# A change to a kernel

A Trainium2 kernel in Tile. Each change is traced through the code before it is run; then its result is given, and at the end why.

## The inputs

From the reference program:

~~~python
D_MODEL = 1024
BATCH = 1
SEQ = 512
DEPTH = 2
GRID_W = 64
CTX_LEN = 256
D_CONV = 512
CONV_K = 31
D_SSD = 512
SSD_HEADDIM = 64
SSD_HEADS = D_SSD // SSD_HEADDIM
SSD_GROUPS = 2
SSD_STATE = 128
SSD_CONV_K = 5
SSD_CHUNK = 128
D_BC = SSD_GROUPS * SSD_STATE
D_XBC = D_SSD + 2 * D_BC
D_MIX = D_CONV + D_SSD
D_IN = 2 * D_CONV + D_SSD + D_XBC + 2 * SSD_HEADS
MOE_GROUPS = 4
MOE_PER_GROUP = 4
N_EXPERTS = MOE_GROUPS * MOE_PER_GROUP
MOE_TOPK = 2
EXPERT_FF = 256
RMS_EPS = 1e-6
LN_EPS = 1e-5
kernel_name = "hymba_conformer_ssd_hmoe_prefix_dit"
_drawn_inputs = setup_inputs
def setup_inputs(seed: int = 0) -> dict:
    key = jax.random.key(seed)
    ks = iter(jax.random.split(key, 40))
    f32 = jnp.float32
    def nrm(shape, scale):
        return scale * jax.random.normal(next(ks), shape, f32)
    def gain(shape):
        return 1.0 + nrm(shape, 0.02)
    dt0 = jnp.exp(jax.random.uniform(next(ks), (DEPTH, 2, SSD_HEADS), f32,
                                     math.log(1e-3), math.log(1e-1)))
    return {
        "x": nrm((BATCH, SEQ, D_MODEL), 1.0),
        "c": nrm((BATCH, D_MODEL), 1.0),
        "ctx": nrm((BATCH, CTX_LEN, D_MODEL), 1.0),
        "c_ctx": nrm((D_MODEL,), 1.0),
        "w_ada": nrm((DEPTH, D_MODEL, 6 * D_MODEL), 0.5 * D_MODEL ** -0.5),
        "b_ada": nrm((DEPTH, 6 * D_MODEL), 0.02),
        "g_mix": gain((DEPTH, D_MODEL)),
        "g_ffn": gain((DEPTH, D_MODEL)),
        "w_in": nrm((DEPTH, D_MODEL, D_IN), D_MODEL ** -0.5),
        "conv_w": nrm((DEPTH, CONV_K, D_CONV), CONV_K ** -0.5),
        "conv_b": nrm((DEPTH, D_CONV), 0.02),
        "conv_ln_g": gain((DEPTH, D_CONV)),
        "conv_ln_b": nrm((DEPTH, D_CONV), 0.02),
        "ssd_conv_w": nrm((DEPTH, SSD_CONV_K, D_XBC), SSD_CONV_K ** -0.5),
        "ssd_conv_b": nrm((DEPTH, D_XBC), 0.02),
        "dt_bias": dt0 + jnp.log(-jnp.expm1(-dt0)),
        "a_log": jnp.log(jax.random.uniform(next(ks), (DEPTH, 2, SSD_HEADS), f32, 1.0, 16.0)),
        "d_skip": gain((DEPTH, SSD_HEADS)),
        "ssd_norm_g": gain((DEPTH, D_SSD)),
        "w_out": nrm((DEPTH, D_MIX, D_MODEL), D_MIX ** -0.5),
        "w_router_group": nrm((DEPTH, D_MODEL, MOE_GROUPS), D_MODEL ** -0.5),
        "b_router_group": nrm((DEPTH, MOE_GROUPS), 0.01),
        "w_router_expert": nrm((DEPTH, D_MODEL, N_EXPERTS), D_MODEL ** -0.5),
        "b_router_expert": nrm((DEPTH, N_EXPERTS), 0.01),
        "w_gate": nrm((DEPTH, N_EXPERTS, D_MODEL, EXPERT_FF), D_MODEL ** -0.5),
        "w_up": nrm((DEPTH, N_EXPERTS, D_MODEL, EXPERT_FF), D_MODEL ** -0.5),
        "w_down": nrm((DEPTH, N_EXPERTS, EXPERT_FF, D_MODEL), EXPERT_FF ** -0.5),
        "g_final": gain((D_MODEL,)),
    }
def setup_inputs(seed=0):
    import zlib
    import numpy as np
    out = dict(_drawn_inputs(seed))
    spreads = {}
    factors = {'ctx': 3.786,
     'c_ctx': 3.158,
     'g_mix': 3.989,
     'g_ffn': 3.431,
     'conv_b': 4.487,
     'conv_ln_g': 7.657,
     'conv_ln_b': 6.524,
     'ssd_conv_b': 4.738,
     'd_skip': 64.0,
     'ssd_norm_g': 6.37,
     'b_router_group': 8.0,
     'b_router_expert': 8.0,
     'g_final': 9.855}
    for name, (base, spread) in spreads.items():
        noise = np.random.default_rng([zlib.crc32(name.encode()), seed]).standard_normal(out[name].shape)
        drawn = base * np.exp(spread * noise) if base else spread * noise
        out[name] = jnp.asarray(drawn.astype(out[name].dtype))
    for name, factor in factors.items():
        out[name] = (out[name] * factor).astype(out[name].dtype)
    return out
~~~

## The kernel

This version passes the check below. Parts that the changes do not touch are left out, as marked.

~~~python
from contextlib import ExitStack
import concourse.bass as bass
import concourse.tile as tile
from concourse import mybir
from concourse.bass import ds
from concourse._compat import with_exitstack
F32 = mybir.dt.float32
F32R = mybir.dt.float32r
BF = mybir.dt.bfloat16
I32 = mybir.dt.int32
AF = mybir.ActivationFunctionType
OP = mybir.AluOpType
AX = mybir.AxisListType
PSUM = bass.MemoryType.PSUM
DRAM = bass.MemoryType.DRAM
P = 128
D = 1024
NL, NX = 512, 256
NT = NL + NX
K8 = 8
NE = 16
NH = 8
RMS_EPS = 1e-6
LN_EPS = 1e-5
EXTRA = (5, 1)
MAXOV = (11, 7)
def bcast(src, offset, ap):
    return bass.AP(tensor=src.tensor, offset=src.offset + offset, ap=ap)
@with_exitstack
def hybrid_kernel(ctx: ExitStack, tc: tile.TileContext, x, c, ctxt, c_ctx, w_ada, b_ada, g_mix, g_ffn,
# ... lines 31 to 35 left out
    V, G, S, T = nc.vector, nc.gpsimd, nc.scalar, nc.tensor
    const = ctx.enter_context(tc.tile_pool(name="const", bufs=1))
    main = ctx.enter_context(tc.tile_pool(name="main", bufs=1))
    sml = ctx.enter_context(tc.tile_pool(name="sml", bufs=2))
    psum = ctx.enter_context(tc.tile_pool(name="psum", bufs=2, space=PSUM))
    dram = ctx.enter_context(tc.tile_pool(name="dram", bufs=1, space=DRAM))
    def mm_tile():
        return psum.tile([P, 1024], F32, name="mm")
    def tp_tile():
        return psum.tile([P, 512], F32, name="tp")
    def sm_tile():
        return psum.tile([P, 512], F32, name="sm")
    def chunk(src, i):
        return src[i * P:(i + 1) * P, :].rearrange("p (s f) -> p s f", s=2)
    def halves(t):
        return t.rearrange("p (s f) -> p s f", s=2)
    def load_x():
        t = main.tile([P, 2, 6, 512], F32, name="bigA")
        for src, c0, c1 in ((x, 0, 4), (ctxt, 4, 6)):
            for h in range(2):
                nc.sync.dma_start(out=t[:, h, c0:c1, :],
                                  in_=src[0].rearrange("(c p) (s f) -> s p c f", p=P, s=2)[h])
        return t
    start_stack = ExitStack()
    startp = start_stack.enter_context(tc.tile_pool(name="startp", bufs=1))
    crow = startp.tile([16, P], F32, name="crow")
    nc.sync.dma_start(out=crow[0:8, :], in_=c[0].rearrange("(k p) -> k p", p=P))
    nc.sync.dma_start(out=crow[8:16, :], in_=c_ctx.rearrange("(k p) -> k p", p=P))
    X = load_x()
    ones = const.tile([P, P], F32, name="ones")
    V.memset(ones, 1.0)
    inv512 = const.tile([P, P], F32, name="inv512")
    V.memset(inv512, 1.0 / 512.0)
    def tri(name, pat, cm, op, dt=F32):
        t = const.tile([P, P], dt, name=name)
        G.affine_select(out=t, in_=ones, pattern=[[pat, P]], compare_op=op, fill=0.0, base=0,
                        channel_multiplier=cm)
        return t
    ident = tri("ident", 1, -1, OP.is_equal)
    LE = tri("LE", 1, -1, OP.is_ge)
    GE = tri("GE", -1, 1, OP.is_ge)
    GT = tri("GT", -1, 1, OP.is_gt)
    LT = tri("LT", 1, -1, OP.is_gt)
    LTb = const.tile([P, P], BF, name="LTb")
    V.tensor_copy(LTb, LT)
    onesb = const.tile([P, P], BF, name="onesb")
    V.memset(onesb, 1.0)
    sel8 = const.tile([P, 4, 2], F32, name="sel8")
    G.affine_select(out=sel8, in_=ones[:, 0:8].rearrange("p (j s) -> p j s", s=2),
                    pattern=[[-32, 4], [-1, 2]], compare_op=OP.is_equal, fill=0.0, base=0,
                    channel_multiplier=1)
    selsum = const.tile([P, 20], F32, name="selsum")
    tmp4 = startp.tile([P, 4, 20], F32, name="tmp4")
    G.affine_select(out=tmp4, in_=ones[:, 0:80].rearrange("p (j s) -> p j s", s=20),
                    pattern=[[-32, 4], [-1, 20]], compare_op=OP.is_equal, fill=0.0, base=0,
                    channel_multiplier=1)
    V.tensor_reduce(selsum, tmp4.rearrange("p j s -> p s j"), axis=AX.X, op=OP.add)
    iota128 = const.tile([P, P], F32, name="iota128")
    G.iota(iota128, pattern=[[1, P]], base=0, channel_multiplier=0, allow_small_or_imprecise_dtypes=True)
    tokid = const.tile([P, 6], F32, name="tokid")
    G.iota(tokid, pattern=[[P, 6]], base=0, channel_multiplier=1, allow_small_or_imprecise_dtypes=True)
    base16 = const.tile([P, 16], F32, name="base16")
    G.iota(base16, pattern=[[P, 16]], base=0, channel_multiplier=0, allow_small_or_imprecise_dtypes=True)
    zrow = const.tile([P, 8], F32, name="zrow")
    V.memset(zrow, 0.0)
    mhalf = const.tile([P, 8], F32, name="mhalf")
    V.memset(mhalf, -0.5)
    def columns(rows, n, name, pool=const):
        ps = sm_tile()
        T.transpose(ps[:, :n], rows, ident[:n, :n])
        t = pool.tile([P, n], F32, name=name)
        V.tensor_copy(t, ps[:, :n])
        return t
    ccol = columns(crow, 16, "ccol", startp)
    csil = startp.tile([P, 16], F32, name="csil")
    S.activation(csil, ccol, AF.Silu)
    cstat = const.tile([P, K8, 16, 2], F32, name="cstat")
    V.tensor_copy(cstat, csil.rearrange("p (s k) -> p k s", s=2)[:, :, None, :].to_broadcast([P, K8, 16, 2]))
    start_stack.close()
    dtb = const.tile([P, 2, 16], F32, name="dtb")
    alog = const.tile([P, 2, 16], F32, name="alog")
    dsk = const.tile([P, 2, 8], F32, name="dsk")
    rb = const.tile([P, 2, 20], F32, name="rb")
    wr = const.tile([P, 2, K8, 32], F32, name="wr")
    pcol = const.tile([P, 120], F32, name="pcol")
    cwcol = [const.tile([P, 124], F32, name=f"cwcol{l}") for l in range(2)]
    av = const.tile([P, 2, 16], F32, name="av")
    def params():
        prow = main.tile([120, P], F32, name="t4", bufs=8)
# ... lines 125 to 127 left out
        cwrow = main.tile([124, 2, P], F32, name="t4", bufs=8)
# ... lines 129 to 148 left out
    def ada_steps(l, t):
        bt = main.tile([P, 512], F32, name="ad", bufs=3)
        nc.sync.dma_start(out=bt, in_=bcast(b_ada, l * 6144 + t * 2048, [[512, 4], [0, 32], [1, 512]]))
        gm = None
        if t != 1:
            gm = main.tile([P, 512], F32, name="ad", bufs=3)
# ... lines 155 to 159 left out
        ps = sm_tile()
        for k in range(K8):
            w = main.tile([P, 2048], F32, name="wraw", bufs=3)
# ... lines 163 to 172 left out
        if t == 0:
            ps = sm_tile()
            for cc in range(4):
                T.matmul(ps[:, cc * 8:cc * 8 + 8], sb[:, cc * P:(cc + 1) * P],
                         sel8.rearrange("p j s -> p (j s)"), start=True, stop=True)
            at = const.tile([P, 4, 4, 2], F32, name=f"adaT{l}")
            V.tensor_copy(at.rearrange("p c j s -> p (c j s)"), ps[:, 0:32])
            adaT[l] = at
        else:
            ad = dram.tile([P, 512], F32, name=f"ada{l}{t}")
# ... lines 183 to 186 left out
    def ada_fill(n):
        while n and queue:
            if next(queue[0], "end") == "end":
                queue.pop(0)
            else:
                n -= 1
    def shift1(l, k, s):
        return adaT[l][:, k % 4, k // 4, s:s + 1]
    def gain1(l, k, s):
        return adaT[l][:, k % 4, 2 + k // 4, s:s + 1]
    def row_bcast(l, *which, tile=None):
        r = main.tile([P, 2, 2, 512], F32, name="wraw", bufs=3) if tile is None else tile
        for i, (t, jj, s) in enumerate(which):
            nc.sync.dma_start(out=r[:, i], in_=bcast(adad[l, t], (64 * jj + s) * 512,
                                                     [[0, P], [32 * 512, 2], [1, 512]]))
        return [r[:, i] for i in range(len(which))]
    def rstd_of(ss, n, width, eps):
        ms = sml.tile([P, 8], F32, name="ms")
        V.tensor_scalar(ms[:, :n], ss[:, :n], 1.0 / width, eps, op0=OP.mult, op1=OP.add)
        r = sml.tile([P, 8], F32, name="rstd")
        G.tensor_tensor(r[:, :n], ms[:, :n], mhalf[:, :n], op=OP.pow)
        return r
    streams = ((0, 4, 0, NL, 0), (4, 6, NL, NT, 1))
    def sumsq(src, ss, i):
        junk = main.tile([P, D], F32, name="t4", bufs=8)
        S.activation(halves(junk), src, AF.Square, accum_out=ss[:, i:i + 1])
    def quarters():
        return [main.tile([P, 4, NT], F32R, name="Hq", bufs=4) for _ in range(4)]
    def modulate(src, n, hi, lo, scale, bias, mode):
        t = main.tile([P, 512], F32, name="t4", bufs=8)
        if mode == 0:
            V.tensor_scalar(t[:, :n], src, scale, bias, op0=OP.mult, op1=OP.add)
        else:
            S.activation(t[:, :n], src, AF.Identity, scale=scale, bias=bias)
        S.copy(hi, t[:, :n])
        (G if mode == 2 else V).tensor_sub(lo, t[:, :n], hi)
    def xcol(X, i, k):
        return X[:, k // 4, i, (k % 4) * P:(k % 4 + 1) * P]
    def norm_in(l, X, begin):
        ss = sml.tile([P, 8], F32, name="ss")
        for c0, c1, t0, t1, s in streams:
            for i in range(c0, c1):
                sumsq(X[:, :, i, :], ss, i)
            r = rstd_of(ss[:, c0:c1], c1 - c0, D, RMS_EPS)
            for i in range(c0, c1):
                V.tensor_scalar(X[:, :, i, :], X[:, :, i, :], r[:, i - c0:i - c0 + 1], None, op0=OP.mult)
        raw = None
        if l == 0:
            st = ExitStack()
            raw = st.enter_context(tc.tile_pool(name="rawp", bufs=1)).tile([P, K8, NT], F32, name="raw")
            for c0, c1, t0, t1, s in streams:
                for k in range(K8):
                    ps = tp_tile()
                    for i in range(c0, c1):
                        T.transpose(ps[:, (i - c0) * P:(i - c0 + 1) * P], xcol(X, i, k), ident)
                    (S.copy if k % 2 else V.tensor_copy)(raw[:, k, t0:t1], ps[:, :t1 - t0])
            for _ in ada_steps(0, 0):
# ... lines 244 to 250 left out
        for c0, c1, t0, t1, s in streams if l else ((0, 0, 0, NT, 0),):
            for k in range(K8):
                for d0, d1, s in ((t0, t1, s),) if l else ((0, NL, 0), (NL, NT, 1)):
                    n = d1 - d0
                    if raw is None:
                        src = tp_tile()[:, :n]
                        for i in range(c0, c1):
                            T.transpose(src[:, (i - c0) * P:(i - c0 + 1) * P], xcol(X, i, k), ident)
                        mode = k % 2
                    else:
# ... lines 261 to 267 left out
    def load_w(src, c0, n, extra=None):
# ... lines 269 to 271 left out
        for k0 in range(0, K8, kper):
            t = main.tile([P, kper, w], F32, name="wp", bufs=2)
# ... lines 274 to 280 left out
    def split_w(raw, eng):
        parts = []
        kper = K8 // len(raw)
        for t in raw:
            hi = main.tile([P, kper, t.shape[2]], F32R, name="t4", bufs=8)
            lo = main.tile([P, kper, t.shape[2]], F32R, name="t4", bufs=8)
            S.copy(hi, t)
            eng.tensor_sub(lo, t, hi)
            parts.append((hi, lo))
        return [(lambda k, a, b, q=q: parts[k // kper][q][:, k % kper, a:b]) for q in range(2)]
    def weights(reqs, eng):
        raw = [load_w(*reqs[0])]
        nxt = None
        for i in range(len(reqs)):
            cur = nxt if nxt is not None else split_w(raw.pop(0), eng)
            nxt = None
            if i + 1 < len(reqs):
                raw.append(load_w(*reqs[i + 1]))
                nxt = split_w(raw.pop(0), eng)
            yield cur
    def mm3(dst, k, lh, ll, rh, rl):
        T.matmul(dst, lh, rh, start=(k == 0), stop=False)
        T.matmul(dst, lh, rl, start=False, stop=False)
        T.matmul(dst, ll, rh, start=False, stop=(k == K8 - 1))
    for l in range(2):
# ... lines 306 to 324 left out
        mixp = mix_stack.enter_context(tc.tile_pool(name=f"mix{l}", bufs=1))
        xz = main.tile([P, 2, 6, 512], F32, name="bigA")
        xs, zs = xz[:, 0], xz[:, 1]
        BT = mixp.tile([P, 2, NT], F32, name="BT")
        CT = mixp.tile([P, 2, NT], F32, name="CT")
        def vtile():
            t = mixp.tile([P, 4, NT], F32, name="v")
            return [t[:, i] for i in range(4)]
        vt = vtile()
        def proj_T(wh, wl, full):
            ps = mm_tile()
            for k in range(K8):
                for t0, t1 in ((0, NL), (NL, NT))[:2 if full else 1]:
                    mm3(ps[:, t0:t1], k, wh(k, 0, P), wl(k, 0, P),
                        hh(k, t0, t1), hl(k, t0, t1))
            return ps
        ng = NL if last else NT
        for i in range(4):
            wh, wl = first.pop() if first else next(stream)
            ps = proj_T(wh, wl, not last)
            S.activation(vt[i][:, :ng], ps[:, :ng], AF.Sigmoid)
# ... lines 346 to 350 left out
        dtr = mixp.tile([P, 2, 6, 8], F32, name="dtr")
        def z_chunk(half, i, wh, wl):
            n = 272 if half == 0 else 256
            only_dt = last and i >= 4
            if only_dt and half == 1:
                return
            a = 256 if only_dt else 0
# ... lines 358 to 371 left out
        dts = mixp.tile([P, 2, 6, 8], F32, name="dts")
        dA = mixp.tile([P, 2, 6, 8], F32, name="dA")
        f96 = lambda t: t.rearrange("p d c h -> p (d c h)")
        u = sml.tile([P, 96], F32, name="sp_u")
        den = sml.tile([P, 96], F32, name="sp_d")
        V.tensor_scalar(den, f96(dtr), -1.0, None, op0=OP.mult)
        V.tensor_tensor(den, den, f96(dtr), op=OP.min)
        S.activation(u, den, AF.Exp)
        V.tensor_scalar(den, u, 2.0, None, op0=OP.add)
        V.reciprocal(den, den)
        V.tensor_mul(u, u, den)
        s2 = sml.tile([P, 96], F32, name="sp_s")
        V.tensor_mul(s2, u, u)
        hn = sml.tile([P, 96], F32, name="sp_h")
        V.tensor_scalar(hn, s2, 2.0 / 17.0, 2.0 / 15.0, op0=OP.mult, op1=OP.add)
        for d in (13, 11, 9, 7, 5, 3, 1):
            V.tensor_mul(hn, hn, s2)
            V.tensor_scalar(hn, hn, 2.0 / d, None, op0=OP.add)
        V.tensor_mul(hn, hn, u)
        V.scalar_tensor_tensor(f96(dts), f96(dtr), 0.0, hn, op0=OP.max, op1=OP.add)
        V.tensor_mul(dA, dts, av[:, l].rearrange("p (d h) -> p d h", d=2)[:, :, None, :].to_broadcast([P, 2, 6, 8]))
        ps = sm_tile()
        dAf, dAb = dA[:, 0].rearrange("p c h -> p (c h)"), dA[:, 1].rearrange("p c h -> p (c h)")
        for a, b, m, r in ((0, 48, LE, dAf), (48, 96, GE, dAb), (96, 144, GT, dAf), (144, 192, LT, dAb),
                           (192, 288, ones, f96(dA))):
            T.matmul(ps[:, a:b], m, r, start=True, stop=True)
        ex = mixp.tile([P, 3, 2, 6, 8], F32, name="ex")
        S.activation(ex.rearrange("p q d c h -> p (q d c h)"), ps[:, :288], AF.Exp)
        V.tensor_mul(ex[:, 1], ex[:, 1], dts)
        cum = mixp.tile([P, 2, 6, 8], F32, name="cum")
        V.tensor_copy(f96(cum), ps[:, 0:96])
        pt = tp_tile()
        T.transpose(pt[0:96, 0:P], f96(cum), ident)
        cumT = main.tile([P, 512], F32, name="ad", bufs=3)
        V.tensor_copy(cumT[0:96, 0:P], pt[0:96, 0:P])
        cumd = dram.tile([96, P], F32, name=f"cumd{l}")
        nc.sync.dma_start(out=cumd, in_=cumT[0:96, 0:P])
        def t2_tile():
            return mixp.tile([P, 512], F32, name="t2", bufs=2)
        def hbc(t, d, c, n):
            return t[:, d, c, :, None].to_broadcast([P, NH, n])
        def hview(t):
            return t.rearrange("p (h q) -> p h q", h=NH)
        def xbc_tile(ct):
            wh, wl = next(stream)
            full = not (last and ct >= 6)
            ps = proj_T(wh, wl, full)
            xpt = main.tile([P, 776], F32, name="t4", bufs=8)
            for a, b in ((0, 2), (514, 518), (774, 776)):
                G.memset(xpt[:, a:b], 0.0)
            S.copy(xpt[:, 2:514], ps[:, 0:512])
            n = 512
            if full:
                S.copy(xpt[:, 518:774], ps[:, 512:768])
                n = 772
            xa = main.tile([P, 772], F32, name="t4", bufs=8)
            for tap in range(5):
                col = pcol[:, 40 + (l * 5 + tap) * 8 + ct:41 + (l * 5 + tap) * 8 + ct]
                if tap == 0:
                    V.tensor_scalar(xa[:, :n], xpt[:, 0:n], col, None, op0=OP.mult)
                else:
                    V.scalar_tensor_tensor(xa[:, :n], xpt[:, tap:tap + n], col, xa[:, :n],
                                           op0=OP.mult, op1=OP.add)
            bcol = pcol[:, 24 + l * 8 + ct:25 + l * 8 + ct]
            segs = ((0, 512, 0), (512, 768, 516))[:2 if full else 1]
            for t0, t1, a0 in segs:
                if ct < 4:
                    dst = xa[:, a0:a0 + t1 - t0]
                elif ct < 6:
                    dst = BT[:, ct - 4, t0:t1]
                else:
                    dst = CT[:, ct - 6, t0:t1]
                S.activation(dst, xa[:, a0:a0 + t1 - t0], AF.Silu, bias=bcol)
                if ct < 4:
                    pt = tp_tile()
                    nch = (t1 - t0) // P
                    for q in range(nch):
                        T.transpose(pt[:, q * P:(q + 1) * P], dst[:, q * P:(q + 1) * P], ident)
                    c0 = t0 // P
                    S.copy(xs[:, c0:c0 + nch, ct * P:(ct + 1) * P],
                           pt[:, :nch * P].rearrange("p (c f) -> p c f", f=P))
        for ct in cts[:6]:
            xbc_tile(ct)
            ada_fill(1 + ct % 2)
        def rest():
            for ct in cts[6:]:
                xbc_tile(ct)
                yield
            wh, wl = next(stream)
            for i in range(6):
                z_chunk(1, i, wh, wl)
                if i % 2:
                    yield
        ada_fill(99)
        left = rest()
        def fill(n):
            for _ in range(n):
                next(left, None)
        def tapc(k, ct):
            return cwcol[l][:, k * 4 + ct:k * 4 + ct + 1]
        acc = mixp.tile([P, 4, NT], F32, name="acc")
        def conv_lat(ct, eng):
            src, dst = vt[ct], acc[:, ct]
            eng.tensor_scalar(dst[:, :NL], src[:, :NL], tapc(15, ct), None, op0=OP.mult)
            s3 = src[:, :NL].rearrange("p (r w) -> p r w", w=64)
            d3 = dst[:, :NL].rearrange("p (r w) -> p r w", w=64)
            for k in range(31):
# ... lines 479 to 484 left out
                else:
# ... lines 486 to 488 left out
                    da, sa = dst[:, b0 * 64:b1 * 64], src[:, (b0 + o) * 64:(b1 + o) * 64]
                eng.scalar_tensor_tensor(da, sa, tapc(k, ct), da, op0=OP.mult, op1=OP.add)
        def conv_ctx(ct, eng):
            src, dst = vt[ct], acc[:, ct]
            eng.tensor_scalar(dst[:, NL:NT], src[:, NL:NT], tapc(15, ct), None, op0=OP.mult)
            for k in range(31):
                o = k - 15
                if o == 0:
                    continue
                a0, a1 = NL + max(0, -o), NT - max(0, o)
                eng.scalar_tensor_tensor(dst[:, a0:a1], src[:, a0 + o:a1 + o], tapc(k, ct), dst[:, a0:a1],
                                         op0=OP.mult, op1=OP.add)
        for ct in range(4):
            conv_lat(ct, V)
            if not last:
                conv_ctx(ct, V)
        def ln_steps():
# ... lines 506 to 513 left out
            for t0, t1 in ((0, NL), (NL, NT))[:1 if last else 2]:
                T.matmul(pm[:, t0:t1], inv512, sq[:, t0:t1], start=True, stop=True)
            V.tensor_tensor(acc[:, :, :ng], acc[:, :, :ng], pm[:, None, :ng].to_broadcast([P, 4, ng]), op=OP.subtract)
            sq2 = vtile()
            for ct in range(4):
                S.activation(sq2[ct][:, :ng], acc[:, ct, :ng], AF.Square)
            for ct in (1, 2, 3):
                G.tensor_add(sq2[0][:, :ng], sq2[0][:, :ng], sq2[ct][:, :ng])
            yield
            n = ng // P
            ps = sm_tile()
            for i in range(n):
                T.matmul(ps[:, i:i + 1], sq2[0][:, i * P:(i + 1) * P], ones[:, 0:1], start=True, stop=True)
            r = rstd_of(ps, n, 512.0, LN_EPS)
            yield
            pr = mm_tile()
            for i in range(n):
                T.matmul(pr[:, i * P:(i + 1) * P], r[:, i:i + 1].to_broadcast([P, P]), ident, start=True, stop=True)
            V.tensor_mul(acc[:, :, :ng], acc[:, :, :ng], pr[:, None, :ng].to_broadcast([P, 4, ng]))
            for ct in range(4):
                S.activation(acc[:, ct, :ng], acc[:, ct, :ng], AF.Silu, scale=pcol[:, 8 + 4 * l + ct:9 + 4 * l + ct],
                             bias=pcol[:, 16 + 4 * l + ct:17 + 4 * l + ct])
            yield
        ln = ln_steps()
# ... lines 538 to 540 left out
        sng = main.tile([P, 512], F32, name="ad", bufs=3)
        nc.sync.dma_start(out=sng, in_=bcast(ssd_norm_g, l * 512, [[0, P], [1, 512]]))
        Sa, Sb, Sc = [main.tile([P, 4, 512], F32, name="wraw", bufs=3) for _ in range(3)]
        St = {4: [Sa[:, 0], Sa[:, 1]], 5: [Sa[:, 2], Sa[:, 3]], 1: [Sb[:, 0], Sb[:, 1]],
              2: [Sb[:, 2], Sb[:, 3]], 0: [Sc[:, 0], None], 3: [None, Sc[:, 1]]}
        v4 = lambda t: t.rearrange("p d (h q) -> p d h q", h=NH)
        both = lambda t, c, n: t[:, :, c, :, None].to_broadcast([P, 2, NH, n])
        for c in (4, 5, 0, 3, 1, 2):
            xw = main.tile([P, 2, 512], F32, name="t4", bufs=8)
            G.tensor_mul(v4(xw), hview(xs[:, c, :])[:, None].to_broadcast([P, 2, NH, 64]), both(ex[:, 1], c, 64))
            pt = tp_tile()
            for g in range(2):
                T.transpose(pt[:, g * P:(g + 1) * P], BT[:, g, c * P:(c + 1) * P], ident)
            Bt = t2_tile()
            V.tensor_copy(Bt[:, :256], pt[:, :256])
            for d in range(2):
                if St[c][d] is None:
                    continue
                ps = sm_tile()
                for g in range(2):
                    T.matmul(ps[:, g * 256:(g + 1) * 256], Bt[:, g * P:(g + 1) * P],
                             xw[:, d, g * 256:(g + 1) * 256], start=True, stop=True)
                S.copy(St[c][d], ps)
        fill(1)
        chain = ((4, 5, 0, 1, 2), (5, 4, 3, 2, 1))
        for i in range(1, 5):
            for d in range(2):
                c0, c1 = chain[d][i - 1], chain[d][i]
                t = mixp.tile([P, 512], F32, name="Y", bufs=3)
                V.tensor_mul(hview(t), hview(St[c0][d]), hbc(ex[:, 2], d, c1, 64))
                (G if d else V).tensor_add(St[c1][d], St[c1][d], t)
        ln_fill()
        fill(1)
        ln_fill()
        prev = ({5: 4, 0: 5, 1: 0, 2: 1, 3: 2}, {4: 5, 3: 4, 2: 3, 1: 2, 0: 1})
        def prep(c):
            for d in range(2):
                e = E[c % 2][d]
                nc.sync.dma_start(out=e.rearrange("p h q -> p (h q)"),
                                  in_=bcast(cumd, (d * 48 + c * 8) * P, [[0, P], [1, NH * P]]))
                for h in range(NH):
                    S.activation(e[:, h, :], e[:, h, :], AF.Relu, scale=-1.0, bias=cum[:, d, c, h:h + 1])
                S.activation(e, e, AF.Exp, scale=-1.0)
                G.affine_select(out=e, in_=e, pattern=[[0, NH], [(1, -1)[d], P]],
                                compare_op=OP.is_ge, fill=0.0, base=0, channel_multiplier=(-1, 1)[d])
        def fin(c):
            dirs = [d for d in range(2) if c in prev[d]]
            pf = mm_tile()
            for d in dirs:
                H = St[prev[d][c]][d]
                for g in range(2):
                    T.matmul(pf[:, d * 512 + g * 256:d * 512 + (g + 1) * 256], CT[:, g, c * P:(c + 1) * P],
                             H[:, g * 256:(g + 1) * 256], start=True, stop=True)
            Y = mixp.tile([P, 512], F32, name="Y", bufs=3)
            G.tensor_mul(hview(Y), hview(xs[:, c, :]), dsk[:, l, :, None].to_broadcast([P, NH, 64]))
            for i, d in enumerate(dirs):
                t = t2_tile()
                V.tensor_mul(hview(t), hview(pf[:, d * 512:(d + 1) * 512]), hbc(ex[:, 0], d, c, 64))
                (V if i else G).tensor_add(Y, Y, t)
            pq = sm_tile()
            for g in range(2):
                T.matmul(pq[:, g * P:(g + 1) * P], BT[:, g, c * P:(c + 1) * P], CT[:, g, c * P:(c + 1) * P],
                         start=True, stop=True)
            for d in range(2):
                e = E[c % 2][d].rearrange("p (g h) q -> p g h q", g=2)
                V.tensor_mul(e, e, pq[:, :256].rearrange("p (g q) -> p g q", g=2)[:, :, None, :].to_broadcast([P, 2, 4, P]))
            G.tensor_mul(v4(xdt), hview(xs[:, c, :])[:, None].to_broadcast([P, 2, NH, 64]), both(dts, c, 64))
            pyT = sm_tile()
            for h in range(0, NH, 2):
                for d in range(2):
                    for j in range(2):
                        T.matmul(pyT[64 * j:64 * j + 64, h * 64:h * 64 + P], xdt[:, d, (h + j) * 64:(h + j + 1) * 64],
                                 E[c % 2][d][:, h + j, :], start=(d == 0), stop=(d == 1))
            yT = t2_tile()
            S.copy(yT, pyT)
            py = tp_tile()
            for f in range(4):
                T.transpose(py[:, f * P:(f + 1) * P], yT[:, f * P:(f + 1) * P], ident)
            V.tensor_add(Y, Y, py)
            V.tensor_mul(Y, Y, zs[:, c, :])
            junk = E[c % 2][0][:, 0:4].rearrange("p h q -> p (h q)")
            ss = sml.tile([P, 8], F32, name="ss")
            S.activation(junk, Y, AF.Square, accum_out=ss[:, 0:1])
            r = rstd_of(ss, 1, 512.0, RMS_EPS)
            V.scalar_tensor_tensor(Y, Y, r[:, 0:1], sng, op0=OP.mult, op1=OP.mult)
            pt = tp_tile()
            for f in range(4):
                T.transpose(pt[:, f * P:(f + 1) * P], Y[:, f * P:(f + 1) * P], ident)
            p3 = pt.rearrange("p (f t) -> p f t", f=4)
            S.copy(mss[0][:, :, c * P:(c + 1) * P], p3)
            V.tensor_sub(mss[1][:, :, c * P:(c + 1) * P], p3, mss[0][:, :, c * P:(c + 1) * P])
        fill(99)
        for _ in ln:
            pass
        mss = [main.tile([P, 4, NT], F32R, name="Hq", bufs=4) for _ in range(2)]
        mcv = [main.tile([P, 4, NT], F32R, name="Hq", bufs=4) for _ in range(2)]
        mh = lambda k, a, b: (mcv, mss)[k // 4][0][:, k % 4, a:b]
        ml = lambda k, a, b: (mcv, mss)[k // 4][1][:, k % 4, a:b]
        act_streams = streams[:1 if last else 2]
        load_wo = lambda n4: load_w(w_out[l], 256 * n4, 256)
        def residual(i):
            src = (chunk(xsave, i) if last else chunk(x[0], i)) if i < 4 else chunk(ctxt[0], i - 4)
            nc.sync.dma_start(out=X1[:, :, i, :], in_=src)
        def out_proj(n4, w, i0):
            wh, wl = w
            cs = slice(256 * (n4 % 2), 256 * (n4 % 2) + 256)
            ps = mm_tile()[:, 0:512]
            for i in range(i0, i0 + 2):
                d = ps[:, (i - i0) * 256:(i - i0 + 1) * 256]
                for k in range(K8):
                    mm3(d, k, mh(k, i * P, (i + 1) * P), ml(k, i * P, (i + 1) * P), wh(k, 0, 256), wl(k, 0, 256))
            t = main.tile([P, 2, 256], F32, name="ad", bufs=3)
            V.tensor_mul(t, ps.rearrange("p (c f) -> p c f", c=2),
                         rows[i0 // 4][:, n4 // 2, None, cs].to_broadcast([P, 2, 256]))
            xc = X1[:, n4 // 2, i0:i0 + 2, cs]
            V.tensor_add(xc, xc, t)
        X1 = xz
        order = tuple(range(ng // P))
        K3 = mixp.tile([P, 3, NH, P], F32, name="v")
        E = ((K3[:, 0], K3[:, 1]), (K3[:, 2], Sc[:, 2:4].rearrange("p a (h q) -> p (a h) q", q=P)))
        def split_conv(cts):
            for ct in cts:
                S.copy(mcv[0][:, ct, :ng], acc[:, ct, :ng])
                (V if ct % 2 else G).tensor_sub(mcv[1][:, ct, :ng], acc[:, ct, :ng], mcv[0][:, ct, :ng])
        prep(0)
        split_conv(range(4))
        acc2 = mixp.tile([P, 3, 2, 512], F32, name="acc")
        xdt = acc2[:, 0]
        rows = row_bcast(l, *[(1, 0, st[4]) for st in act_streams], tile=acc2[:, 1:3])
        ws = {}
        for c in order:
            if c < order[-1]:
                prep(c + 1)
            fin(c)
            residual(c)
            if c < 2:
                ws[c] = split_w(load_wo(c), (V, G)[c])
            if c % 2:
                for n4 in range(2):
                    out_proj(n4, ws[n4], c - 1)
        for n4 in range(2, 4):
            ws[n4] = split_w(load_wo(n4), G)
        for n4 in range(2, 4):
            for i0 in order[::2]:
                out_proj(n4, ws[n4], i0)
        mix_stack.close()
        moe_stack = ExitStack()
        moep = moe_stack.enter_context(tc.tile_pool(name=f"moe{l}", bufs=1))
        nchk = 4 if last else 6
        ntok = nchk * P
        E_x, M_x = EXTRA[l], MAXOV[l]
        nblk = NE + M_x
        nst = (NE + E_x) * P
        h2d = dram.tile([ntok, D], F32, name=f"h2d{l}")
        ysl = dram.tile([nst + 1, D], F32, name=f"ysl{l}")
        nc.sync.dma_start(out=ysl[nst:nst + 1, :].rearrange("o (p k) -> (o p) k", p=P), in_=zrow)
        h2q = [main.tile([P, 4, NT], F32, name="Hq", bufs=4) for _ in range(2)]
        for c0, c1, t0, t1, s in act_streams:
            gr, sr = row_bcast(l, (2, 0, s), (1, 1, s))
            for i in range(c0, c1):
                ss = sml.tile([P, 8], F32, name="ss")
                sumsq(X1[:, :, i, :], ss, 0)
                r = rstd_of(ss, 1, D, RMS_EPS)
                h2 = main.tile([P, D], F32, name="t4", bufs=8)
                V.scalar_tensor_tensor(halves(h2), X1[:, :, i, :], r[:, 0:1], gr, op0=OP.mult, op1=OP.mult)
                V.tensor_add(halves(h2), halves(h2), sr)
                nc.scalar.dma_start(out=h2d[i * P:(i + 1) * P, :], in_=h2)
                for h in range(2):
                    pt = tp_tile()
                    for k in range(4):
                        T.transpose(pt[:, k * P:(k + 1) * P], h2[:, (4 * h + k) * P:(4 * h + k + 1) * P], ident)
                    S.copy(h2q[h][:, :, i * P:(i + 1) * P], pt.rearrange("p (k t) -> p k t", k=4))
        pl = mm_tile()
        for kk in range(2):
# ... lines 715 to 718 left out
        lp = main.tile([P, NT], F32, name="t4", bufs=8)
        V.tensor_copy(lp[:, :ntok], pl[:, :ntok])
        pg = sm_tile()
        for i in range(nchk):
            T.matmul(pg[:, i * 20:(i + 1) * 20], lp[:, i * P:(i + 1) * P], selsum, start=True, stop=True)
        def rt(name, *shape, dt=F32):
            return moep.tile([P, *shape], dt, name=name)
        C = nchk
        lg = rt("lg", C, 20)
        V.tensor_add(lg, pg[:, :C * 20].rearrange("p (c e) -> p c e", c=C), rb[:, l, None, :].to_broadcast([P, C, 20]))
        L4, L16 = lg[:, :, 0:4], lg[:, :, 4:20]
        def bc4(t, n=4):
            return t[:, :, None].to_broadcast([P, C, n])
        def first_onehot(vals, mx, name):
            eq = rt(name + "e", C, 4)
            V.tensor_tensor(eq, vals, bc4(mx), op=OP.is_equal)
            for j in range(1, 4):
                V.tensor_max(eq[:, :, j], eq[:, :, j], eq[:, :, j - 1])
            oh = rt(name, C, 4)
            V.tensor_copy(oh[:, :, 0], eq[:, :, 0])
            V.tensor_sub(oh[:, :, 1:4], eq[:, :, 1:4], eq[:, :, 0:3])
            return oh
        gmax = rt("gmax", C)
        V.tensor_reduce(gmax, L4, axis=AX.X, op=OP.max)
        ge = rt("ge", C, 4)
        V.tensor_sub(ge, L4, bc4(gmax))
        S.activation(ge, ge, AF.Exp)
        gprob = rt("gprob", C)
        V.tensor_reduce(gprob, ge, axis=AX.X, op=OP.add)
        V.reciprocal(gprob, gprob)
        ohg = first_onehot(L4, gmax, "ohg")
        el16 = rt("el16", C, 4, 4)
        V.tensor_mul(el16, L16.rearrange("p c (g e) -> p c g e", g=4), ohg[:, :, :, None].to_broadcast([P, C, 4, 4]))
        el = rt("el", C, 4)
        V.tensor_reduce(el, el16.rearrange("p c g e -> p c e g"), axis=AX.X, op=OP.add)
        emax = rt("emax", C)
        V.tensor_reduce(emax, el, axis=AX.X, op=OP.max)
        V.tensor_sub(el, el, bc4(emax))
        S.activation(el, el, AF.Exp)
        v1 = rt("v1", C)
        V.tensor_reduce(v1, el, axis=AX.X, op=OP.max)
        oh1 = first_onehot(el, v1, "oh1")
        el2 = rt("el2", C, 4)
        V.scalar_tensor_tensor(el2, oh1, -2.0, el, op0=OP.mult, op1=OP.add)
        v2 = rt("v2", C)
        V.tensor_reduce(v2, el2, axis=AX.X, op=OP.max)
# ... lines 765 to 772 left out
        OH = rt("OH", 2, C, 16)
        for q, o in enumerate((oh1, oh2)):
            V.tensor_mul(OH[:, q].rearrange("p c (g e) -> p c g e", g=4), ohg[:, :, :, None].to_broadcast([P, C, 4, 4]),
                         o[:, :, None, :].to_broadcast([P, C, 4, 4]))
        OHs = rt("OHs", C, 16, dt=BF)
        V.tensor_add(OHs, OH[:, 0], OH[:, 1])
        pk = sm_tile()
        T.matmul(pk[:, :C * 16], LTb, OHs.rearrange("p c e -> p (c e)"), start=True, stop=True)
        T.matmul(pk[:, 256:256 + C * 16], onesb, OHs.rearrange("p c e -> p (c e)"), start=True, stop=True)
        tot = pk[:, 256:256 + C * 16].rearrange("p (c e) -> p c e", e=16)
        cum = rt("cum", C + 1, 16)
        V.memset(cum[:, 0], 0.0)
        for i in range(C):
            V.tensor_add(cum[:, i + 1], cum[:, i], tot[:, i])
        cnt = cum[:, C]
        R = rt("R", C, 16)
        V.tensor_add(R, pk[:, :C * 16].rearrange("p (c e) -> p c e", e=16), cum[:, :C])
        nov = rt("nov", 16)
        V.tensor_scalar(nov, cnt, 128.0, None, op0=OP.is_gt)
# ... lines 792 to 801 left out
        V.tensor_sub(Dv, ninc, nov)
        V.tensor_scalar(Dv, Dv, 128.0, 128.0 * (NE - 1), op0=OP.mult, op1=OP.add)
        V.tensor_sub(Dv, Dv, base16)
        SL = rt("SL", C, 16)
        V.scalar_tensor_tensor(SL, R, 128.0, Dv[:, None, :].to_broadcast([P, C, 16]), op0=OP.is_ge, op1=OP.mult)
        V.tensor_add(SL, SL, R)
        V.tensor_add(SL, SL, base16[:, None, :].to_broadcast([P, C, 16]))
        V.tensor_mul(OH, OH, SL[:, None].to_broadcast([P, 2, C, 16]))
        slot = rt("slot", 2, C)
        V.tensor_reduce(slot, OH, axis=AX.X, op=OP.add)
        sloti = rt("sloti", 2, C, dt=I32)
        V.tensor_copy(sloti, slot)
        slotc = rt("slotc", 2, C, dt=I32)
        V.tensor_scalar(slotc, slot, float(nst), None, op0=OP.min)
        bi, ri = rt("bi", 2, C, dt=I32), rt("ri", 2, C, dt=I32)
        V.tensor_scalar(bi, sloti, 7, None, op0=OP.arith_shift_right)
        V.tensor_scalar(ri, sloti, 127, None, op0=OP.bitwise_and)
# ... lines 819 to 821 left out
        RK = [main.tile([P, C, P], F32, name="t4", bufs=8) for q in range(2)]
        for q in range(2):
            V.tensor_tensor(RK[q], iota128[:, None, :].to_broadcast([P, C, P]),
                            rf[:, q, :, None].to_broadcast([P, C, P]), op=OP.is_equal)
        BO = rt("BO", 2 * C, nblk, 2)
        V.tensor_tensor(BO[:, :, :, 0], iota128[:, None, :nblk].to_broadcast([P, 2 * C, nblk]),
                        bf.rearrange("p q c -> p (q c)")[:, :, None].to_broadcast([P, 2 * C, nblk]), op=OP.is_equal)
        V.tensor_mul(BO[:, :, :, 1], BO[:, :, :, 0],
                     wts.rearrange("p q c -> p (q c)")[:, :, None].to_broadcast([P, 2 * C, nblk]))
        for q in range(2):
            V.tensor_mul(BO[:, q * C:(q + 1) * C, :, 0], BO[:, q * C:(q + 1) * C, :, 0],
                         tokid[:, :C, None].to_broadcast([P, C, nblk]))
        pt = sm_tile()
        for i in range(2 * C):
            T.matmul(pt[:, :nblk * 2], RK[i // C][:, i % C, :], BO[:, i].rearrange("p b v -> p (b v)"),
                     start=(i == 0), stop=(i == 2 * C - 1))
        pt3 = pt[:, :nblk * 2].rearrange("p (b v) -> p b v", v=2)
        idx = rt("idx", nblk, dt=I32)
        V.tensor_copy(idx, pt3[:, :, 0])
        cw = rt("cw", nblk)
        V.tensor_copy(cw, pt3[:, :, 1])
        eb = moep.tile([1, M_x + 1], F32, name="eb")
        ebc = moep.tile([1, M_x, 16], F32, name="ebc")
        V.tensor_tensor(ebc, ninc[0:1, None, :].to_broadcast([1, M_x, 16]),
                        iota128[0:1, :M_x, None].to_broadcast([1, M_x, 16]), op=OP.is_le)
        V.tensor_reduce(eb[:, :M_x], ebc, axis=AX.X, op=OP.add)
        V.tensor_scalar(eb[:, :M_x], eb[:, :M_x], float(NE - 1), None, op0=OP.min)
        V.tensor_scalar(eb[:, M_x:], ninc[0:1, 15:16], float(E_x), None, op0=OP.max)
        ebi = moep.tile([1, M_x + 1], I32, name="ebi")
        V.tensor_copy(ebi, eb)
        idxd = dram.tile([M_x, P], I32, name=f"idxd{l}")
        cwd = dram.tile([M_x, P], F32, name=f"cwd{l}")
        ebd = dram.tile([M_x, 1], I32, name=f"ebd{l}")
# ... lines 855 to 866 left out
        def load_expert(e, kind):
            if kind == 0:
                ts = [moep.tile([P, 6144], F32, name="we", bufs=1)]
            elif kind == 1:
                ts = [main.tile([P, 3072], F32, name="Hq", bufs=4) for _ in range(2)]
            else:
                ts = [main.tile([P, 2048], F32, name="wraw", bufs=3) for _ in range(3)]
# ... lines 874 to 876 left out
            W = []
# ... lines 878 to 893 left out
        def gather(icol):
            xg = main.tile([P, D], F32, name="t4", bufs=8)
            G.indirect_dma_start(out=xg, out_offset=None, in_=h2d,
                                 in_offset=bass.IndirectOffsetOnAxis(ap=icol, axis=0))
            return xg
        def turn(xg):
            xT = main.tile([P, K8, P], F32, name="t4", bufs=8)
            xg3 = xg.rearrange("t (p k) -> t k p", k=K8)
            for h in range(2):
                pt = tp_tile()
                for k in range(4):
                    T.transpose(pt[:, k * P:(k + 1) * P], xg3[:, 4 * h + k, :], ident)
                (S.copy if h else V.tensor_copy)(xT[:, 4 * h:4 * h + 4, :], pt.rearrange("p (k t) -> p k t", k=4))
            return xT
        def up(w, xT, wcol):
            ph = sm_tile()
            for q in range(2):
                for k in range(K8):
                    T.matmul(ph[:, q * 256:(q + 1) * 256], xT[:, k, :], w[q][k], start=(k == 0), stop=(k == K8 - 1))
            hid = main.tile([P, 512], F32, name="ad", bufs=3)
            S.activation(hid[:, 0:256], ph[:, 0:256], AF.Silu)
            V.scalar_tensor_tensor(hid[:, 0:256], hid[:, 0:256], wcol, ph[:, 256:512], op0=OP.mult, op1=OP.mult)
            return hid
        def turn_hid(hid):
            pt = sm_tile()
            h3 = hid[:, 0:256].rearrange("t (p k) -> t k p", k=2)
            for k in range(2):
                T.transpose(pt[:, k * P:(k + 1) * P], h3[:, k, :], ident)
            V.tensor_copy(hid[:, 256:512], pt[:, 0:256])
            return hid[:, 256:512].rearrange("p (k t) -> p k t", k=2)
        def down(w, hT, dst):
            py = mm_tile()
            for h in range(2):
                for k in range(2):
                    T.matmul(py[:, h * 512:(h + 1) * 512], hT[:, k, :], w[2][k][:, h * 512:(h + 1) * 512],
                             start=(k == 0), stop=(k == 1))
            y = main.tile([P, D], F32, name="t4", bufs=8)
            V.tensor_copy(y[:, 0:512], py[:, 0:512])
            S.copy(y[:, 512:1024], py[:, 512:1024])
            if dst is not None:
                nc.scalar.dma_start(out=dst, in_=y)
            return y
        nb = NE + E_x
        ws, hids = {}, {}
        def fetch(b):
            if b < NE:
                e = b
            else:
                e = nc.sync.value_load(ebi[0:1, b - NE:b - NE + 1], min_val=0, max_val=NE - 1)
            ws[b] = load_expert(e, (0, 1, 1, 2)[b % 4])
            return gather(idx[:, b:b + 1])
# ... lines 945 to 956 left out
        with tc.For_i(E_x, nrun) as i:
            ic = moep.tile([P, 1], I32, name="icl")
            nc.sync.dma_start(out=ic, in_=idxd[ds(i, 1)].rearrange("a p -> p a"))
            wc = moep.tile([P, 1], F32, name="wcl")
            nc.sync.dma_start(out=wc, in_=cwd[ds(i, 1)].rearrange("a p -> p a"))
            ec = moep.tile([1, 1], I32, name="ecl")
# ... lines 963 to 966 left out
            icf = moep.tile([P, 1], F32, name="icf")
            V.tensor_copy(icf, ic)
            for c0, c1, t0, t1, s in act_streams:
                for j in range(c0, c1):
                    pick = moep.tile([P, P], F32, name="pick")
# ... lines 972 to 975 left out
                    t = main.tile([P, D], F32, name="t4", bufs=8)
# ... lines 977 to 981 left out
        for c0, c1, t0, t1, s in act_streams:
            for i in range(c0, c1):
                ya = main.tile([P, D], F32, name="t4", bufs=8)
                yb = main.tile([P, D], F32, name="t4", bufs=8)
# ... lines 986 to 994 left out
        X = X1
        if not last:
            xsave = dram.tile([NL, D], F32, name="xsave")
            for i in range(4):
                nc.scalar.dma_start(out=chunk(xsave, i), in_=X[:, :, i, :])
    gf = main.tile([P, D], F32, name="t4", bufs=8)
    nc.sync.dma_start(out=gf, in_=bcast(g_final, 0, [[0, P], [1, D]]))
    ss = sml.tile([P, 8], F32, name="ss")
# ... lines 1003 to 1005 left out
    for i in range(4):
        o = main.tile([P, D], F32, name="t4", bufs=8)
        V.scalar_tensor_tensor(halves(o), X[:, :, i, :], r[:, i:i + 1], halves(gf), op0=OP.mult, op1=OP.mult)
        nc.sync.dma_start(out=out[0, i * P:(i + 1) * P, :], in_=o)
_INS = ["x", "c", "ctx", "c_ctx", "w_ada", "b_ada", "g_mix", "g_ffn", "w_in", "conv_w", "conv_b",
# ... lines 1011 to 1013 left out
_OUTS = [((1, 512, 1024), "float32")]
def kernel(**inputs):
# ... lines 1016 to 1022 left out
    for name in _INS:
        a = _np.ascontiguousarray(inputs[name])
        arrays[f"in_{name}_dram"] = a
        args.append(nc.dram_tensor(f"in_{name}_dram", a.shape, _mybir.dt.from_np(a.dtype), kind="ExternalInput").ap())
    for i, (shape, dtype) in enumerate(_OUTS):
        dt = _mybir.dt.from_np(_np.dtype(dtype))
        args.append(nc.dram_tensor(f"out_{i}_dram", shape, dt, kind="ExternalOutput").ap())
# ... lines 1030 to 1035 left out
~~~

## The check

Each version is built for the chip and then run in the instruction-level simulator with its race detector on. The run must end, and the outputs must be finite and agree with the reference within bounds. A version can fail by a data race, a semaphore race, a deadlock, NaN or inf, wrong values, a read of memory that it has not written, or a refusal by the build. The simulator fills memory that was never written with NaN and refuses most reads of bytes that still belong to an earlier tile. Tile gives a tile its slot at its first write; tiles of one tag take their slots in the order in which the code first writes them, while other ready work may be reordered; a deadlock over slots is found when the kernel is built. The race detector takes semaphore waits and drains, with what follows from them, as order. Queue order serves between TensorE's matmuls and transposes, except in the row-tile case below; on another engine it does not order a compute instruction's write after an earlier compute instruction's read, whatever the distance. It also counts as data races, when nothing orders them, two engines on one PSUM bank and 32-partition quadrant, reads included; two matmuls from different row tiles of one tiling mode into one bank and quadrant; and two Pool instructions in which different Q7 cores both read or both write the same 16 partitions, the cores being counted from each operand's start partition. A wait on an engine's compute instruction covers its earlier compute instructions. Most reads of SBUF or PSUM bytes last written under another tensor's name are refused, padding included.

## Change 1, to the kernel above

~~~diff
--- before.py
+++ after.py
@@ -398,12 +398,12 @@
         ex = mixp.tile([P, 3, 2, 6, 8], F32, name="ex")
         S.activation(ex.rearrange("p q d c h -> p (q d c h)"), ps[:, :288], AF.Exp)
         V.tensor_mul(ex[:, 1], ex[:, 1], dts)
-        cum = mixp.tile([P, 2, 6, 8], F32, name="cum")
-        V.tensor_copy(f96(cum), ps[:, 0:96])
+        ncum = mixp.tile([P, 2, 6, 8], F32, name="ncum")
+        V.tensor_scalar(f96(ncum), ps[:, 0:96], -1.0, None, op0=OP.mult)
         pt = tp_tile()
-        T.transpose(pt[0:96, 0:P], f96(cum), ident)
+        T.transpose(pt[0:96, 0:P], f96(ncum), ident)
         cumT = main.tile([P, 512], F32, name="ad", bufs=3)
-        V.tensor_copy(cumT[0:96, 0:P], pt[0:96, 0:P])
+        V.tensor_scalar(cumT[0:96, 0:P], pt[0:96, 0:P], -1.0, None, op0=OP.mult)
         cumd = dram.tile([96, P], F32, name=f"cumd{l}")
         nc.sync.dma_start(out=cumd, in_=cumT[0:96, 0:P])
         def t2_tile():
@@ -579,11 +579,12 @@
                 nc.sync.dma_start(out=e.rearrange("p h q -> p (h q)"),
                                   in_=bcast(cumd, (d * 48 + c * 8) * P, [[0, P], [1, NH * P]]))
                 for h in range(NH):
-                    S.activation(e[:, h, :], e[:, h, :], AF.Relu, scale=-1.0, bias=cum[:, d, c, h:h + 1])
-                S.activation(e, e, AF.Exp, scale=-1.0)
-                G.affine_select(out=e, in_=e, pattern=[[0, NH], [(1, -1)[d], P]],
-                                compare_op=OP.is_ge, fill=0.0, base=0, channel_multiplier=(-1, 1)[d])
-        def fin(c):
+                    S.activation(e[:, h, :], e[:, h, :], AF.Exp, bias=ncum[:, d, c, h:h + 1])
+        def scores(c):
+            pq = sm_tile()
+            for g in range(2):
+                T.matmul(pq[:, g * P:(g + 1) * P], BT[:, g, c * P:(c + 1) * P], CT[:, g, c * P:(c + 1) * P],
+                         start=True, stop=True)
             dirs = [d for d in range(2) if c in prev[d]]
             pf = mm_tile()
             for d in dirs:
@@ -591,20 +592,22 @@
                 for g in range(2):
                     T.matmul(pf[:, d * 512 + g * 256:d * 512 + (g + 1) * 256], CT[:, g, c * P:(c + 1) * P],
                              H[:, g * 256:(g + 1) * 256], start=True, stop=True)
+            for d in range(2):
+                for g in range(2):
+                    e = E[c % 2][d][:, 4 * g:4 * g + 4, :]
+                    V.scalar_tensor_tensor(e, e, 1.0, pq[:, None, g * P:(g + 1) * P].to_broadcast([P, 4, P]),
+                                           op0=OP.min, op1=OP.mult)
+                G.affine_select(out=E[c % 2][d], in_=E[c % 2][d], pattern=[[0, NH], [(1, -1)[d], P]],
+                                compare_op=OP.is_ge, fill=0.0, base=0, channel_multiplier=(-1, 1)[d])
+            G.tensor_mul(v4(xdt), hview(xs[:, c, :])[:, None].to_broadcast([P, 2, NH, 64]), both(dts, c, 64))
             Y = mixp.tile([P, 512], F32, name="Y", bufs=3)
             G.tensor_mul(hview(Y), hview(xs[:, c, :]), dsk[:, l, :, None].to_broadcast([P, NH, 64]))
             for i, d in enumerate(dirs):
                 t = t2_tile()
                 V.tensor_mul(hview(t), hview(pf[:, d * 512:(d + 1) * 512]), hbc(ex[:, 0], d, c, 64))
                 (V if i else G).tensor_add(Y, Y, t)
-            pq = sm_tile()
-            for g in range(2):
-                T.matmul(pq[:, g * P:(g + 1) * P], BT[:, g, c * P:(c + 1) * P], CT[:, g, c * P:(c + 1) * P],
-                         start=True, stop=True)
-            for d in range(2):
-                e = E[c % 2][d].rearrange("p (g h) q -> p g h q", g=2)
-                V.tensor_mul(e, e, pq[:, :256].rearrange("p (g q) -> p g q", g=2)[:, :, None, :].to_broadcast([P, 2, 4, P]))
-            G.tensor_mul(v4(xdt), hview(xs[:, c, :])[:, None].to_broadcast([P, 2, NH, 64]), both(dts, c, 64))
+            return Y
+        def inside(c, Y):
             pyT = sm_tile()
             for h in range(0, NH, 2):
                 for d in range(2):
@@ -618,11 +621,11 @@
                 T.transpose(py[:, f * P:(f + 1) * P], yT[:, f * P:(f + 1) * P], ident)
             V.tensor_add(Y, Y, py)
             V.tensor_mul(Y, Y, zs[:, c, :])
-            junk = E[c % 2][0][:, 0:4].rearrange("p h q -> p (h q)")
             ss = sml.tile([P, 8], F32, name="ss")
-            S.activation(junk, Y, AF.Square, accum_out=ss[:, 0:1])
+            S.activation(yT, Y, AF.Square, accum_out=ss[:, 0:1])
             r = rstd_of(ss, 1, 512.0, RMS_EPS)
             V.scalar_tensor_tensor(Y, Y, r[:, 0:1], sng, op0=OP.mult, op1=OP.mult)
+        def turn_y(c, Y):
             pt = tp_tile()
             for f in range(4):
                 T.transpose(pt[:, f * P:(f + 1) * P], Y[:, f * P:(f + 1) * P], ident)
@@ -667,17 +670,25 @@
         acc2 = mixp.tile([P, 3, 2, 512], F32, name="acc")
         xdt = acc2[:, 0]
         rows = row_bcast(l, *[(1, 0, st[4]) for st in act_streams], tile=acc2[:, 1:3])
-        ws = {}
+        ws, units, Ys = {}, [], {}
         for c in order:
+            Ys[c] = scores(c)
             if c < order[-1]:
                 prep(c + 1)
-            fin(c)
-            residual(c)
+            if units:
+                out_proj(*units.pop(0))
+            if c:
+                turn_y(c - 1, Ys[c - 1])
+                residual(c - 1)
+            inside(c, Ys[c])
             if c < 2:
                 ws[c] = split_w(load_wo(c), (V, G)[c])
-            if c % 2:
-                for n4 in range(2):
-                    out_proj(n4, ws[n4], c - 1)
+            if c and c % 2 == 0:
+                units += [(n4, ws[n4], c - 2) for n4 in range(2)]
+        turn_y(c, Ys[c])
+        residual(c)
+        for u in units + [(n4, ws[n4], c - 1) for n4 in range(2)]:
+            out_proj(*u)
         for n4 in range(2, 4):
             ws[n4] = split_w(load_wo(n4), G)
         for n4 in range(2, 4):
~~~

### Trace

1. The hunks in order.
 - Hunk 1: `cum` becomes `ncum` (mixp, [P,2,6,8]), written negated. The transpose reads `ncum`, and `cumT` (tag "ad") is negated back before the DMA into `cumd`.
 - Hunk 2: in `prep`, Relu, Exp with scale -1 and the Pool mask become one Exp per head with `bias=ncum`. `fin` is split, and `scores` issues `pq` (tag "sm") before `pf` (tag "mm").
 - Hunk 3: the E times `pq` product becomes four `scalar_tensor_tensor` with min 1.0, followed by the mask. The `xdt` write moves ahead of Y. `scores` returns Y (tag "Y", 3 slots).
 - Hunk 4: the square's dump moves from E to `yT` (tag "t2", 2 slots). `turn_y` is split off.
 - Hunk 5: the loop delays `turn_y`, `residual` and `out_proj`, using `units` and `Ys`.

2. Sign and names. `ps[:, 0:96]` holds the running sums of dA. `ncum` is the negation, its transpose is the negation, and `-1.0` again gives `cumT` = cum exactly. So `cumd` keeps its meaning. `ncum` is fully written by `V.tensor_scalar(f96(ncum), ps[:, 0:96], -1.0, ...)` before the transpose and before `prep`. The bias `ncum[:, d, c, h:h + 1]` is a [P,1] SBUF operand, which ACT takes. No printed line still reads the old SSD `cum`; the later `cum = rt("cum", ...)` is the router's own. The diagonal gives exp(0) = 1.

3. Values of the old and the new E. Before, partition p and column q held exp(-relu(cum_p - cum_q)), which never exceeds 1. Now the Exp alone writes exp(cum_q - cum_p), with nothing bounding the argument. For d = 0, the wanted half is q ≥ p, where the argument is at most 0. In the half that the mask later drops, q < p, it is the sum of |dA| over the tokens between them, which is positive. For d = 1 the halves swap. How large is it?

4. Size of the argument. `dA` is `dts` times `av`. The reference's a_log is the log of a uniform draw on 1 to 16, so the rate averages about 8.5; the lines that fill `av` are left out, but its role is the negative rate. `g_mix` is multiplied by 3.989, so the normed input to `w_in` has an rms near 4, and with `w_in` scaled by D_MODEL ** -0.5 the raw dt has a spread near 4. The bias is softplus inverse of 1e-3 to 1e-1, about -7 to -2.3, with its middle near -4.6. Softplus of such a draw averages about 0.25 to 0.3. The product is about 2 per token, and over 127 tokens about 270. fp32 exp overflows just above 88. Heads with a small rate may stay below, but there are 16 head-directions, six chunks in layer 0 and two layers, so many masked entries pass 88. The ACT page states that a +Inf input gives +Inf, and an fp32 result beyond the range has no finite value. `S.activation(e[:, h, :], e[:, h, :], AF.Exp, bias=ncum...)` therefore writes inf into E.

5. Does the inf travel? `V.scalar_tensor_tensor(e, e, 1.0, pq..., op0=OP.min, op1=OP.mult)` takes min(inf, 1) = 1 before the multiply, so no inf times 0 arises. The `affine_select` then writes 0.0 in that half. On the kept half the argument is at most rounding above 0, and min restores 1. Numerically the output is sound. The inf does exist in SBUF between the Exp and the min, written by one instruction and read by another. The check names inf among its failures; it does not say whether an intermediate one is tested.

6. Operand legality of the new product. E[c % 2][d][:, 4g:4g+4, :] is [P,4,128] in SBUF, and `pq[:, None, g*P:(g+1)*P]` broadcast to the same shape is the only PSUM input. The PSUM page allows one PSUM tensor input on VectorE. The `Sc[:, 2:4]` view has heads 128 apart over both a values, so slicing heads works. Pool's select touches only SBUF.

7. E's two sets. c = 0: `scores(0)` uses set 0, `prep(1)` fills set 1, `inside(0)` reads set 0. c = 1: `scores(1)` on set 1, then `prep(2)` refills set 0, after `inside(0)`'s matmuls in the code, so Tile adds the wait. c = 5: no prep. The last readers of a set always precede its refill. `Sc[:, 0]` and `Sc[:, 1]` hold states and do not overlap columns 2:4.

8. Slots. "Y": at c = 3 Y(2) waits for `turn_y(2)` while Y(3) is written; two live, three slots. "t2": t, t, yT per chunk; t(c+1) needs only releases from code already traced. The Square into `yT` follows the four transposes that read it, a tracked write after read. "sm": pq(c), pyT(c), with the next pq(c+1) taking a slot freed by pq(c). "mm": pf(c) then one `out_proj` tile, each evacuated before a third is needed. "ad": `sng` holds one slot through the last `inside`, leaving two for `out_proj`'s t. No cycle closes. `xdt` is single, written in `scores(c)`, read in `inside(c)`, and rewritten only in `scores(c+1)`.

9. Is `X1`, the same tile as `xs` and `zs`, overwritten early? `residual(c-1)` writes both halves of chunk c-1. `xs[:, c-1]` was last read in `scores(c-1)` and `zs[:, c-1]` in `inside(c-1)`, both earlier in the code. That closes it.

10. Delayed units. c = 2 appends i0 = 0 for n4 0 and 1, after `turn_y` and `residual` of chunks 0 and 1. c = 3 pops n4 0; c = 4 pops n4 1, then appends i0 = 2, chunk 3 being turned that trip; c = 5 pops (0, 2). The tail turns chunk 5, then runs (1, 2), (0, 4), (1, 4). All six pairs occur once. With four chunks: c = 3 pops (0, 0), and the tail runs (1, 0), (0, 2), (1, 2). `ws[2]` is split only after these, so its "t4" slots wait on earlier code alone.

11. Weighing. Order, slots, shapes and final values hold. What remains is the infinity that the lone Exp writes for masked pairs, certain on these inputs, since the Relu that bounded it is gone and the min comes one instruction late. If the simulator tests each result for finiteness, it stops at `prep(0)` in layer 0; if only outputs are tested, the version would pass. The forecast leans to a stop on inf on the way, with a pass as the close alternative.

Verdict before the run: it produces NaN or inf (chance of passing: 42 in 100).

### Result

The version produced NaN or inf.

~~~text
NonfiniteError: dt.float32@wraw_1961_set+1024:[[2048, 128], [1, 128]]_acted has 7189 nonfinite elements, 43.878173828125%
~~~

## Trying a fix

Step 4 found this overflow. Offset 1024 in a 2048-wide `wraw` row is `Sc[:, 2]`: `E[1][1]`, head 0, hence an odd-chunk `prep`, not step 11's `prep(0)`. Its 7189 infs fit the 8128 masked pairs. The masked arguments must be bounded before Exp.

~~~diff
--- before.py
+++ after.py
@@ -579,4 +579,6 @@
                 nc.sync.dma_start(out=e.rearrange("p h q -> p (h q)"),
                                   in_=bcast(cumd, (d * 48 + c * 8) * P, [[0, P], [1, NH * P]]))
+                G.affine_select(out=e, in_=e, pattern=[[0, NH], [(1, -1)[d], P]],
+                                compare_op=OP.is_ge, fill=-1e30, base=0, channel_multiplier=(-1, 1)[d])
                 for h in range(NH):
                     S.activation(e[:, h, :], e[:, h, :], AF.Exp, bias=ncum[:, d, c, h:h + 1])
@@ -598,6 +600,4 @@
                     V.scalar_tensor_tensor(e, e, 1.0, pq[:, None, g * P:(g + 1) * P].to_broadcast([P, 4, P]),
                                            op0=OP.min, op1=OP.mult)
-                G.affine_select(out=E[c % 2][d], in_=E[c % 2][d], pattern=[[0, NH], [(1, -1)[d], P]],
-                                compare_op=OP.is_ge, fill=0.0, base=0, channel_multiplier=(-1, 1)[d])
             G.tensor_mul(v4(xdt), hview(xs[:, c, :])[:, None].to_broadcast([P, 2, NH, 64]), both(dts, c, 64))
             Y = mixp.tile([P, 512], F32, name="Y", bufs=3)
~~~

The mask moves ahead of Exp with fill -1e30, which a finite bias cannot lift, so dropped pairs give 0 and 0 times `pq` stays 0. Kept pairs have arguments of at most rounding above 0, and `OP.min` still caps them at 1. Instruction count and tiles are unchanged. The remaining risk is a fault in the delayed loop that the early stop hid; steps 7 to 10 find its order and slots sound, so a pass is likely. Chance of passing: 86 in 100.

The patched version passed the check.

The pass confirms that masking ahead of Exp removes the fault: the patch cures it for the check, with values on kept pairs as before. It gives up one part of the change: the mask no longer follows the product, so each Exp in `prep` now waits for Pool's mask, which it did not do in the kernel above, where the mask came after the Exp. The kept `OP.min` and the delayed loop passed with it but were not tested alone, and the patched version was not run on a chip.

## Why change 1 failed

The rule that decides the case is the check's, and the message shows it applied to an instruction's own result: what `S.activation` computes must be finite, even if later instructions would discard it.

Before the change, the Relu ahead of the Exp with scale -1.0 kept every value at or below 1. In the changed code, `op0=OP.min` turns inf into 1 and the mask then writes 0.0, so a chip's output should be unharmed (not run).

On a chip. Only the checker objects to this; by the code and the pages no harm to the result on a chip follows (not run).

The trace in hindsight. The forecast was right, by the right cause. Steps 3 and 4 decided it: unbounded argument, then overflow.

Step 11 is false in "it stops at `prep(0)` in layer 0": prep(0) writes `K3[:, 0]` and `K3[:, 1]`, while the message names the wraw view, used by odd chunks only; it does not name the layer.

Step 4's "averages about 0.25 to 0.3" is low: its own mean of -4.6 and spread of 4 give about 0.33, so about 2.8 per token and 360 over 127. The overflow stands.

Step 8's "t, t, yT per chunk" is false for chunks 4 and 5: `prev` gives each of them one direction, so one t. Its finding on the slots stands.

The result settles step 5's doubt: this intermediate is tested. The patched version keeps the loop order and slots of steps 7 to 10, and its pass supports them.

To carry over. When a change to a masked decay drops the clamp ahead of an Exp, bound the exponent in the half that the mask discards, using the real inputs. A min or mask after the Exp leaves the infinity in the intermediate, where this check tests it.
